# A change to a kernel

A Trainium2 kernel in Tile. Each change is traced through the code before it is run; then its result is given, and at the end why.

## The inputs

From the reference program:

~~~python
D_MODEL = 1024
BATCH = 1
SEQ = 1024
DEPTH = 2
CTX_LEN = 256
GRID_W = 64
NORM_EPS = 1e-6
D_MIX = D_MODEL
RG_WIDTH = D_MIX // 4
SSD_WIDTH = D_MIX // 4
DA_WIDTH = D_MIX - RG_WIDTH - SSD_WIDTH
RG_HEADS = 4
RG_BLOCK = RG_WIDTH // RG_HEADS
RG_CONV = 4
RG_C = 8.0
SSD_HEADDIM = 64
SSD_HEADS = SSD_WIDTH // SSD_HEADDIM
SSD_GROUPS = 2
SSD_STATE = 64
SSD_CONV = 4
SSD_CHUNK = 128
SSD_XBC = SSD_WIDTH + 2 * SSD_GROUPS * SSD_STATE
DA_HEADS = 4
DA_HEAD_DIM = DA_WIDTH // (2 * DA_HEADS)
DA_V_DIM = 2 * DA_HEAD_DIM
ROPE_BASE = 10000.0
Q_BLOCK = 128
D_FF = ((8 * D_MODEL + 3 * 256 - 1) // (3 * 256)) * 256
IN_SIZES = (RG_WIDTH, RG_WIDTH, SSD_WIDTH, SSD_XBC, 2 * SSD_HEADS, DA_WIDTH, DA_WIDTH, DA_HEADS * DA_V_DIM)
D_IN = sum(IN_SIZES)
IN_OFFSETS = tuple(int(v) for v in np.cumsum(IN_SIZES)[:-1])
kernel_name = "hybrid_rglru_ssd_diffattn_dit_block"
F32 = jnp.float32
~~~

The reference program's inputs, by name, type and shape:

~~~text
x: float32 [1, 1024, 1024]
c: float32 [1, 1024]
ctx: float32 [1, 256, 1024]
c_ctx: float32 [1024]
w_mod: float32 [2, 1024, 6144]
b_mod: float32 [2, 6144]
norm1_g: float32 [2, 1024]
w_in: float32 [2, 1024, 2824]
rg_conv_w: float32 [2, 4, 256]
rg_conv_b: float32 [2, 256]
rg_w_a: float32 [2, 2, 4, 64, 64]
rg_b_a: float32 [2, 2, 256]
rg_w_x: float32 [2, 2, 4, 64, 64]
rg_b_x: float32 [2, 2, 256]
rg_lambda: float32 [2, 2, 256]
ssd_conv_w: float32 [2, 4, 512]
ssd_conv_b: float32 [2, 512]
ssd_dt_bias: float32 [2, 2, 4]
ssd_a_log: float32 [2, 2, 4]
ssd_d: float32 [2, 4]
ssd_norm_g: float32 [2, 256]
da_lambda: float32 [2, 4, 64]
da_subln_g: float32 [2, 128]
w_out: float32 [2, 1024, 1024]
norm2_g: float32 [2, 1024]
w_gate: float32 [2, 1024, 2816]
w_up: float32 [2, 1024, 2816]
w_down: float32 [2, 2816, 1024]
final_norm_g: float32 [1024]
~~~

## The kernel

This version passes the check below. Parts that the changes do not touch are left out, as marked.

~~~python
import math
from contextlib import ExitStack
import concourse.bass as bass
import concourse.tile as tile
from concourse import mybir
from concourse._compat import with_exitstack
F32 = mybir.dt.float32
F32R = mybir.dt.float32r
AF = mybir.ActivationFunctionType
ALU = mybir.AluOpType
AX = mybir.AxisListType
P = 128
DM = 1024
KD = 8
NCX = 256
NLAT = 1024
T = NCX + NLAT
DEPTH = 2
DFF = 2816
# ... lines 20 to 25 stand in the diff
GAP = 3
LAT0 = NCX + GAP
PADW = NCX + GAP + NLAT + GAP
CVW = NCX + GAP + NLAT
SEGS = ((0, 0, 256), (256, LAT0, 512), (768, LAT0 + 512, 512))
R_BMOD, R_N1, R_N2, R_RCW, R_RCB, R_RBA, R_RBX, R_RLAM = 0, 48, 56, 64, 72, 74, 78, 82
R_SCW, R_SCB, R_SNG, R_SUB, NROW = 86, 102, 106, 108, 109
@with_exitstack
def kernel_body(ctx: ExitStack, tc: tile.TileContext, I, out, dbg=None):
    nc = tc.nc
    sy = nc.sync
# ... lines 37 to 40 left out
    const = ctx.enter_context(tc.tile_pool(name="const", bufs=1))
    wp = ctx.enter_context(tc.tile_pool(name="wp", bufs=1))
    tmp = ctx.enter_context(tc.tile_pool(name="tmp", bufs=6))
    uid = [0]
# ... lines 45 to 52 stand in the diff
        PS[0] = open_pool("ps", n, bass.MemoryType.PSUM)
    def close_banks():
        PS[0].release()
    def bank(shape):
        return PS[0].tile(shape, F32, tag="b", name=nm("b"))
    def t2k(shape, dt=F32):
        return tmp.tile(shape, dt, tag="t", name=nm("t"))
# ... lines 60 to 67 left out
    def split(hi, lo, src, lo_eng=None):
        act.copy(hi, src)
        (lo_eng or dve).tensor_tensor(lo, src, hi.bitcast(F32), ALU.subtract)
    def weave(dep, fill):
        need = 0
        for more in dep:
            need += more
            while need > 0:
                got = next(fill, None)
                if got is None:
                    break
                need -= got
    def run(gen):
        for _ in gen:
            pass
# ... lines 83 to 88 stand in the diff
            self.i = self.nd = self.ns = 0
        def add(self, parts, shape, eng=None, scale=None):
            self.specs.append((parts, shape, eng, scale))
        def dma(self):
            while self.nd < len(self.specs) and self.nd < self.ns + RAWB:
                parts, shape = self.specs[self.nd][:2]
                t = wp.tile(shape, F32, tag="raw", name=nm("wr"), bufs=RAWB)
                for dst, src in parts:
                    sy.dma_start(t if dst is None else t[dst], src)
                self.raw[self.nd] = t
                self.nd += 1
        def prepare(self, upto):
            while self.ns < min(upto, len(self.specs)):
                self.dma()
                _, shape, eng, scale = self.specs[self.ns]
                t = self.raw.pop(self.ns)
                hi = wp.tile(shape, F32R, tag="hi", name=nm("wh"), bufs=SPLB)
                lo = wp.tile(shape, F32R, tag="lo", name=nm("wl"), bufs=SPLB)
# ... lines 107 to 114 left out
        def get(self):
            self.prepare(self.i + 1)
            self.i += 1
            return self.out.pop(self.i - 1)
        def ahead(self, n=1):
            self.prepare(self.i + n)
    W = Weights()
    def cols(w, c0, n=P):
        return w[:, c0:c0 + n].rearrange("(k p) f -> p k f", p=P)
# ... lines 124 to 159 stand in the diff
    dve.memset(oh[:, 0, 0:64], 1.0)
# ... lines 161 to 215 stand in the diff
        act.activation(e, e, AF.Exp, scale=-1.0)
        dve.tensor_scalar(s, e, 2.0, None, ALU.add)
        dve.reciprocal(s, s)
        dve.tensor_tensor(s, s, e, ALU.mult)
        dve.tensor_tensor(s2, s, s, ALU.mult)
        dve.tensor_scalar(q, s2, 1.0 / 17, None, ALU.mult)
        for i in (15, 13, 11, 9, 7, 5, 3):
            dve.scalar_tensor_tensor(q, q, 1.0 / i, s2, ALU.add, ALU.mult)
# ... lines 224 to 248 stand in the diff
    cx = t2k([P, 16])
    dve.tensor_copy(cx, cps)
    cth = t2k([P, 16])
    act.activation(cth, cx, AF.Tanh, scale=0.5)
    dve.scalar_tensor_tensor(cth, cth, 1.0, cx, ALU.add, ALU.mult)
# ... lines 254 to 277 stand in the diff
        if k == 0:
            ADA[0] = PS[0].tile([P, 256], F32, tag="ada", name=nm("ada"), bufs=1)
        ps = ADA[0]
        for j in range(4):
            pe.matmul(ps[32 * j:32 * j + 32, :], cst[:, k, :], raw[:, j, :],
                      start=(k == 0), stop=(k == KD - 1), tile_position=(0, 32 * j))
# ... lines 284 to 302 left out
    def dram(shape, name):
        return tc.dram_tile(shape, F32, name=nm(name))
    def norm_add(acc, h, b, d):
        s0, n = BLK[b]
        if d == 0:
            act.activation(acc, h[:, d, s0:s0 + n], AF.Square)
        else:
# ... lines 310 to 339 stand in the diff
        return norm(h, b, lambda d: A1[l][:, v, d:d + 1], lambda d: sect(l, 0, b, d), x, acc, pl)
    def norm2(l, h, b, x, acc=None):
        v = 1 if b == "c" else 0
        return norm(h, b, lambda d: A2[l][:, v, d:d + 1], lambda d: sect(l, 3, b, d), x, acc)
    def new_x(xp, b):
        n = BLK[b][1]
        return (xp.tile([P, KD, n], F32R, tag="xh" + b, name=nm("xh")),
                xp.tile([P, KD, n], F32R, tag="xl" + b, name=nm("xl")))
    def proj(w, X, b):
        n = BLK[b][1]
        ps = bank([P, n])
# ... lines 351 to 354 left out
    def ptime(b):
        return BLK[b][1] * 24 * 0.417e-3
    def unit(X, blks, evac, done=None, ada=0):
# ... lines 358 to 366 left out
        act.activation(t, ps, AF.Tanh, scale=0.5)
        dve.scalar_tensor_tensor(dst, t, 1.0, ps, ALU.add, ALU.mult)
    for l in range(DEPTH):
        last = l == DEPTH - 1
# ... lines 371 to 386 left out
        for hd in range(4):
            wcol(w_in, C_K + hd * P, dve)
            wcol(w_in, C_Q + hd * P, None, 0.125)
        for b in ("ab" if last else "cab"):
            for d in range(KD):
                wcol(I["w_out"][l], d * P)
        for fp in range(NF // 2):
            for fi in range(2):
                wcol(I["w_gate"][l], (2 * fp + fi) * P)
                wcol(I["w_up"][l], (2 * fp + fi) * P)
# ... lines 397 to 422 stand in the diff
        half = par[l]["half"]
        ca = par[l]["ca"]
        ob = "ab" if last else "cab"
        mixD = [dram([P, T], "mix") for _ in range(8)]
        qD = [dram([P, T], "q") for _ in range(4)]
        kD = [dram([P, T], "k") for _ in range(4)]
# ... lines 429 to 438 stand in the diff
        for n_, s_ in (("raw", [P, 10, 8]), ("dt", [P, 10, 8]), ("a", [P, 10, 8]), ("ah", [P, 10, 8]), ("al", [P, 10, 8]),
# ... lines 440 to 448 stand in the diff
            pool.memset(pad[:, 2 + NCX:2 + NCX + GAP], 0.0)
            pool.memset(pad[:, PADW - 1:PADW], 0.0)
            def evac(b, ps):
                s0, n = BLK[b]
                o = 2 + (s0 if b == "c" else s0 + GAP)
# ... lines 454 to 461 left out
        RGS = {}
        def rgx_unit(ch):
            return conv_unit(lambda j: R_RCW + 2 * j + ch, R_RCB + ch, pt, lambda cv: RGS.__setitem__(("x", ch), cv), "xc")
        def rgg_unit(ch):
            G = rgt("G")
            RGS["g", ch] = G
            def evac(b, ps):
                s0, n = BLK[b]
                o = s0 if b == "c" else s0 + GAP
                act.activation(G[:, o:o + n], ps, AF.Gelu_apprx_tanh)
            return unit(X, ob, evac)
# ... lines 473 to 480 left out
        def z_unit(c2):
            def evac(b, ps):
                s0, n = BLK[b]
                zt = t2k([P, n])
                silu2(zt, ps)
                sy.dma_start(zD[:, c2, s0:s0 + n], zt)
            return unit(X, ob, evac)
        def rglru(ch):
            xc = RGS["x", ch]
            G = RGS["g", ch]
# ... lines 491 to 497 stand in the diff
                    bd[d, wi] = t
            H = []
            yield 4
            for d in range(2):
                R, IX, A, Q = rgt("R"), rgt("I"), rgt("A"), rgt("Q")
# ... lines 503 to 509 left out
                cc = 2 * d + ch
# ... lines 511 to 535 left out
        def v_half(hv):
            w4 = [W.get(), W.get()]
            n = 256 if hv else 264
            for j in range(10):
                b = "c" if j < 2 else ("a" if j < 6 else "b")
                o = j * P - BLK[b][0]
                ps = bank([P, n])
# ... lines 543 to 550 stand in the diff
                    dve.tensor_copy(dtp["raw"][:, j, :], ps[:, 256:264])
                else:
# ... lines 553 to 560 stand in the diff
        weave(rglru(0), f1 := lazy(*[(lambda c=c: xbc_unit(c)) for c in (2, 3, 0, 1)]))
# ... lines 562 to 568 stand in the diff
            def st(shape, tag, bufs=1, dt=F32, p=sp):
                return p.tile(shape, dt, tag=tag, name=nm(tag), bufs=bufs)
            dve.tensor_tensor(dtraw, dtraw, bc8[l][:, 0:1, :].to_broadcast([P, 10, 8]), ALU.add)
            softplus(dtv.rearrange("p j c -> p (j c)"), dtraw.rearrange("p j c -> p (j c)"), [P, 80])
            dve.tensor_tensor(adt, dtv, bc8[l][:, 1:2, :].to_broadcast([P, 10, 8]), ALU.mult)
            act.copy(adhr, adt)
            act.copy(adh, adhr.bitcast(F32))
# ... lines 576 to 589 stand in the diff
            pool.memset(Hent[64:128, 1, :], 0.0)
            XIN, XT, BWS, OTH = {}, {}, {}, {}
            def load_x(j):
                XIN[j] = st([P, 4, P], "xin", 4)
                sy.dma_start(XIN[j], xbcD[:, :, j * P:(j + 1) * P])
# ... lines 595 to 741 left out
        def qk_unit(hd, isq):
            dst = (qD if isq else kD)[hd]
            def evac(b, ps):
                s0, n = BLK[b]
                y = t2k([P, n])
                if b == "c":
                    act.copy(y, ps)
                else:
                    o = s0 - NCX
                    rt = t2k([P, n])
                    dve.stream_shuffle(rt, ps, [i ^ 16 for i in range(32)])
                    dve.tensor_tensor(y, ps, cosT[:, o:o + n], ALU.mult)
                    pool.tensor_tensor(rt, rt, sinT[:, o:o + n], ALU.mult)
# ... lines 755 to 761 stand in the diff
        sy.dma_start(cosT, I["k_rope"][:, 0, :])
# ... lines 763 to 806 stand in the diff
            return NCX if qb == 0 else T
# ... lines 808 to 847 stand in the diff
            if part == 0:
                HD["o", hd, qb] = bank([P, 256])
            op = HD["o", hd, qb]
# ... lines 851 to 906 stand in the diff
            s0, n = BLK[b]
            sy.dma_start(h[:, :, s0:s0 + n], hD[:, :, s0:s0 + n])
            mx = new_x(xp, b)
            for k in range(KD):
                mr = t2k([P, n])
# ... lines 912 to 914 left out
        def outproj(b, mx):
            s0, n = BLK[b]
            ACC[b] = None
            acc = None
# ... lines 919 to 929 stand in the diff
            mx = load_mix(b)
            g = outproj(b, mx)
            if pend is not None:
                next(g)
                weave(pend, g)
            run(g)
# ... lines 936 to 941 stand in the diff
                s0, n = BLK[b]
                g = proj(wg, X2, b)
                u = proj(wu, X2, b)
# ... lines 945 to 952 stand in the diff
                    adaln_step(96)
                yield 2 * ptime(b)
        def down(b, wd, acc=False):
# ... lines 956 to 972 stand in the diff
                g = gate_up(fi, ob)
                if pend is not None:
                    early = [next(g) for _ in range(len(ob) - 1)] if False else None
                    weave(pend, g_lim(g, len(ob) - 1))
                    pend = None
# ... lines 978 to 982 left out
            elif not last:
                X = {}
                for b in ob:
# ... lines 986 to 988 left out
                    run(g)
                    X[b] = new_x(xp, b)
                    if b == "c":
                        preload(LN_EXP)
                    pend = norm1(1, h, b, X[b], ACC[b])
# ... lines 994 to 999 stand in the diff
    gr = wp.tile([P, DM], F32, tag="raw", name=nm("gr"), bufs=RAWB)
    sy.dma_start(gr, I["final_norm_g"].partition_broadcast(P))
    for j in range(2, 10):
        ps2 = []
        ss = t2k([P, 4])
# ... lines 1005 to 1014 left out
        o = wp.tile([P, DM], F32, tag="hi" if j % 2 else "lo", name=nm("fo"), bufs=SPLB)
        for q in range(2):
            dve.scalar_tensor_tensor(o[:, 512 * q:512 * q + 512], ps2[q].rearrange("p a b -> p (a b)"), ss[:, 3:4],
                                     gr[:, 512 * q:512 * q + 512], ALU.mult, ALU.mult)
        sy.dma_start(out[0, (j - 2) * P:(j - 1) * P, :], o)
# ... lines 1020 to 1028 stand in the diff
def _shape_constants():
    import numpy as np
    f = np.float32
# ... lines 1032 to 1034 left out
    half = 32
# ... lines 1036 to 1043 left out
    rope = np.stack([np.concatenate([cos, cos]), np.concatenate([sin, sin])], axis=1)
# ... lines 1045 to 1063 left out
~~~

## The check

Each version is built for the chip and then run in the instruction-level simulator with its race detector on. The run must end, and the outputs must be finite and agree with the reference within bounds. A version can fail by a data race, a semaphore race, a deadlock, NaN or inf, wrong values, a read of memory that it has not written, or a refusal by the build. The simulator fills memory that was never written with NaN and refuses most reads of bytes that still belong to an earlier tile. Tile gives a tile its slot at its first write; tiles of one tag take their slots in the order in which the code first writes them, while other ready work may be reordered; a deadlock over slots is found when the kernel is built.

## Change 1, to the kernel above

~~~diff
--- before.py
+++ after.py
@@ -20,6 +20,7 @@
 NF = DFF // P
 EPS = 1e-6
 RAWB, SPLB, ADAB = 2, 3, 2
+TAILQ = 2
 BLK = {"c": (0, 256), "a": (256, 512), "b": (768, 512)}
 C_RGX, C_RGG, C_Z, C_XBC, C_DT, C_Q, C_K, C_V = 0, 256, 512, 768, 1280, 1288, 1800, 2312
 LN_EXP = "natural_log_exp_and_others"
@@ -45,8 +46,10 @@
     def nm(s):
         uid[0] += 1
         return f"{s}{uid[0]}"
-    def open_pool(name, bufs=1, space=None):
+    def open_pool(name, bufs=1, space=None, side=None):
         kw = {} if space is None else {"space": space}
+        if side is not None:
+            kw["side"] = side
         return tc.alloc_tile_pool(name=nm(name), bufs=bufs, reuse_waits="tile", **kw)
     PS = [None]
     def open_banks(n):
@@ -83,6 +86,15 @@
     def chain(*gens):
         for g in gens:
             yield from g
+    def alternate(*gens):
+        gens = list(gens)
+        while gens:
+            for g in list(gens):
+                got = next(g, None)
+                if got is None:
+                    gens.remove(g)
+                else:
+                    yield got
     class Weights:
         def __init__(self):
             self.specs, self.raw, self.out = [], {}, {}
@@ -124,36 +136,37 @@
     def preload(name):
         return tc.keep_in_program_order(act.preload_act_table_set(name))
     open_banks(7)
-    xp = open_pool("x")
-    hf = open_pool("hf")
+    hf = open_pool("hf", side="right")
     h = hf.tile([P, KD, T], F32, name=nm("h"))
+    st0 = open_pool("st0", side="right")
+    stx = open_pool("stx")
     XT0 = {}
     def load_in(i):
         src = I["ctx"][0, i * P:(i + 1) * P, :] if i < 2 else I["x"][0, (i - 2) * P:(i - 1) * P, :]
-        XT0[i] = wp.tile([P, DM], F32, tag=("hi", "lo")[i % 2], name=nm("xt"), bufs=SPLB)
+        XT0[i] = stx.tile([P, DM], F32, name=nm("xt"))
         sy.dma_start(XT0[i], src)
     def tr_in(i):
-        if i + 6 < 10:
-            load_in(i + 6)
         for q in range(2):
             ps = bank([P, 4, P])
             for j in range(4):
                 pe.transpose(ps[:, j, :], XT0[i][:, (4 * q + j) * P:(4 * q + j + 1) * P], ident)
             (dve.tensor_copy if q else act.copy)(h[:, 4 * q:4 * q + 4, i * P:(i + 1) * P], ps)
-    for i in range(4):
-        load_in(i)
+    load_in(0)
+    load_in(1)
     cr = const.tile([16, P], F32, name="cr")
+    ident = const.tile([P, P], F32, name="ident")
     act.dma_start(cr[0:8, :], I["c"].rearrange("o (k p) -> (o k) p", p=P))
     act.dma_start(cr[8:16, :], I["c_ctx"].rearrange("(k p) -> k p", p=P))
-    cm = const.tile([P, 4, P], F32, name="cm")
-    ident = const.tile([P, P], F32, name="ident")
     act.dma_start(ident, I["k_ident"])
-    act.dma_start(cm, I["k_masks"])
-    M_LE, M_GE, M_GT, M_LT = (cm[:, i, :] for i in range(4))
+    cm = const.tile([P, 2, P], F32, name="cm")
+    cm2 = t2k([P, 2, P])
+    act.dma_start(cm, I["k_masks"][:, 0:2, :])
+    act.dma_start(cm2, I["k_masks"][:, 2:4, :])
+    M_LE, M_GE = cm[:, 0, :], cm[:, 1, :]
     gtr = const.tile([P, P], F32R, name="gtr")
     ltr = const.tile([P, P], F32R, name="ltr")
     ohr = const.tile([P, 2, P], F32R, name="ohr")
-    oh = const.tile([P, 2, P], F32, name="oh")
+    oh = t2k([P, 2, P])
     ones = const.tile([P, P], F32, name="ones")
     epsc = const.tile([P, 1], F32, name="epsc")
     dve.memset(oh, 0.0)
@@ -161,55 +174,9 @@
     dve.memset(oh[:, 1, 64:128], 1.0)
     dve.memset(ones, 1.0)
     dve.memset(epsc, EPS)
-    act.copy(gtr, M_GT)
-    act.copy(ltr, M_LT)
+    act.copy(gtr, cm2[:, 0, :])
+    act.copy(ltr, cm2[:, 1, :])
     act.copy(ohr, oh)
-    prmT, bc8, dsk, nlam = [], [], [], []
-    for l in range(DEPTH):
-        pr = t2k([NROW, P])
-        def rows(r0, src):
-            n = src.shape[0]
-            act.dma_start(pr[r0:r0 + n, :], src)
-        rows(R_BMOD, I["b_mod"][l].rearrange("(r p) -> r p", p=P))
-        rows(R_N1, I["norm1_g"][l].rearrange("(r p) -> r p", p=P))
-        rows(R_N2, I["norm2_g"][l].rearrange("(r p) -> r p", p=P))
-        rows(R_RCW, I["rg_conv_w"][l].rearrange("j (r p) -> (j r) p", p=P))
-        rows(R_RCB, I["rg_conv_b"][l].rearrange("(r p) -> r p", p=P))
-        rows(R_RBA, I["rg_b_a"][l].rearrange("j (r p) -> (j r) p", p=P))
-        rows(R_RBX, I["rg_b_x"][l].rearrange("j (r p) -> (j r) p", p=P))
-        rows(R_RLAM, I["rg_lambda"][l].rearrange("j (r p) -> (j r) p", p=P))
-        rows(R_SCW, I["ssd_conv_w"][l].rearrange("j (r p) -> (j r) p", p=P))
-        rows(R_SCB, I["ssd_conv_b"][l].rearrange("(r p) -> r p", p=P))
-        rows(R_SNG, I["ssd_norm_g"][l].rearrange("(r p) -> r p", p=P))
-        rows(R_SUB, I["da_subln_g"][l].rearrange("(r p) -> r p", p=P))
-        ps = bank([P, P])
-        pe.transpose(ps[:, 0:NROW], pr, ident[0:NROW, 0:NROW])
-        t = const.tile([P, NROW], F32, name=nm("prm"))
-        dve.tensor_copy(t, ps[:, 0:NROW])
-        prmT.append(t)
-        b8 = const.tile([P, 2, 8], F32, name=nm("b8"))
-        act.dma_start(b8[:, 0, :], I["ssd_dt_bias"][l].rearrange("a h -> (a h)").partition_broadcast(P))
-        act.dma_start(b8[:, 1, :], I["ssd_a_log"][l].rearrange("a h -> (a h)").partition_broadcast(P))
-        act.activation(b8[:, 1, :], b8[:, 1, :], AF.Exp)
-        dve.tensor_scalar(b8[:, 1, :], b8[:, 1, :], -1.0, None, ALU.mult)
-        bc8.append(b8)
-        dk = const.tile([P, 2], F32, name=nm("dk"))
-        dsrc = I["ssd_d"][l].rearrange("(g h) -> h g", h=2)
-        for hh in range(2):
-            act.dma_start(dk[64 * hh:64 * hh + 64, :], dsrc[hh].partition_broadcast(64))
-        dsk.append(dk)
-        lam_init = 0.8 - 0.6 * math.exp(-0.3 * l)
-        lv = t2k([P, 4, 64])
-        act.dma_start(lv, I["da_lambda"][l].rearrange("a d -> (a d)").partition_broadcast(P).rearrange("p (a d) -> p a d", a=4))
-        lw = const.tile([P, 4], F32, name=nm("lw"))
-        pr2 = t2k([P, 2, 64])
-        dve.tensor_tensor(pr2[:, 0, :], lv[:, 0, :], lv[:, 1, :], ALU.mult)
-        dve.tensor_tensor(pr2[:, 1, :], lv[:, 2, :], lv[:, 3, :], ALU.mult)
-        dve.tensor_reduce(lw[:, 0:2], pr2, AX.X, ALU.add)
-        act.activation(lw[:, 0:2], lw[:, 0:2], AF.Exp)
-        dve.tensor_tensor(lw[:, 2:3], lw[:, 1:2], lw[:, 0:1], ALU.subtract)
-        dve.tensor_scalar(lw[:, 3:4], lw[:, 2:3], -lam_init, None, ALU.add)
-        nlam.append(lw[:, 3:4])
     def softplus(dst, x, shape):
         e, s, s2, q = (t2k(shape) for _ in range(4))
         dve.scalar_tensor_tensor(e, x, -1.0, x, ALU.mult, ALU.max)
@@ -224,25 +191,6 @@
         dve.scalar_tensor_tensor(q, q, 1.0, s, ALU.add, ALU.mult)
         dve.tensor_scalar(q, q, 2.0, None, ALU.mult)
         dve.scalar_tensor_tensor(dst, x, 0.0, q, ALU.max, ALU.add)
-    par = []
-    for l in range(DEPTH):
-        t = prmT[l]
-        d = {}
-        half = const.tile([P, NROW], F32, name=nm("hf"))
-        dve.tensor_scalar(half, t, 0.5, None, ALU.mult)
-        d["half"] = half
-        ca = const.tile([P, 2, 4], F32, name=nm("ca"))
-        nl = t2k([P, 4])
-        dve.tensor_scalar(nl, t[:, R_RLAM:R_RLAM + 4], -1.0, None, ALU.mult)
-        softplus(ca[:, 0, :], nl, [P, 4])
-        dve.tensor_scalar(ca[:, 1, :], ca[:, 0, :], 4.0, None, ALU.mult)
-        dve.tensor_scalar(ca[:, 0, :], ca[:, 0, :], -4.0, None, ALU.mult)
-        d["ca"] = ca
-        lam_init = 0.8 - 0.6 * math.exp(-0.3 * l)
-        gs = const.tile([P, 1], F32, name=nm("gs"))
-        dve.tensor_scalar(gs, t[:, R_SUB:R_SUB + 1], 1.0 - lam_init, None, ALU.mult)
-        d["gs"] = gs
-        par.append(d)
     cst = const.tile([P, KD, 32], F32, name="cst")
     cps = bank([P, 16])
     pe.transpose(cps, cr, ident[0:16, 0:16])
@@ -254,24 +202,25 @@
     dve.memset(cst, 0.0)
     for v in range(2):
         dve.tensor_scalar(cst[:, :, v:v + 1].rearrange("p k o -> p (k o)"), cth[:, 8 * v:8 * v + 8], 0.5, None, ALU.mult)
+    prmT, bc8, dsk, nlam = [], [], [], []
     modT = [const.tile([P, 2, 48], F32, name=nm("mod")) for _ in range(DEPTH)]
     A1 = [const.tile([P, 2, 8], F32, name=nm("A1")) for _ in range(DEPTH)]
     A2 = [const.tile([P, 2, 8], F32, name=nm("A2")) for _ in range(DEPTH)]
     ADA = {"dma": 0, "i": 0}
     ADA_STEPS = [(l, g, half, k) for l in range(DEPTH) for g in range(3) for half in range(2) for k in range(KD)]
-    def adaln_dma(upto):
+    def adaln_dma(upto, pl=None):
         while ADA["dma"] < min(upto, len(ADA_STEPS)):
             l, g, half, k = ADA_STEPS[ADA["dma"]]
-            t = wp.tile([P, 4, 256], F32, tag="ada", name=nm("aw"), bufs=ADAB)
+            t = (pl or wp).tile([P, 4, 256], F32, tag="ada", name=nm("aw"), bufs=12 if pl else ADAB)
             src = I["w_mod"][l][k * P:(k + 1) * P, 2048 * g:2048 * (g + 1)].rearrange("p (j n) -> p j n", j=4)
             sy.dma_start(t, src[:, :, 256 * half:256 * half + 256])
             ADA["w", ADA["dma"]] = t
             ADA["dma"] += 1
-    def adaln_step(upto):
+    def adaln_step(upto, pl=None):
         i = ADA["i"]
         if i >= upto:
             return
-        adaln_dma(i + ADAB)
+        adaln_dma(min(i + 12, 16) if pl else i + ADAB, pl)
         ADA["i"] += 1
         l, g, half, k = ADA_STEPS[i]
         raw = ADA.pop(("w", i))
@@ -310,30 +259,37 @@
             sq = t2k([P, n])
             act.activation(sq, h[:, d, s0:s0 + n], AF.Square)
             dve.tensor_tensor(acc, acc, sq, ALU.add)
-    def new_acc(b, pl=None):
-        tag = "nacc" if pl is None else "nacc" + b
-        return (pl or tmp).tile([P, BLK[b][1]], F32, tag=tag, name=nm("nacc"), bufs=1)
+    def new_acc(b):
+        return tmp.tile([P, BLK[b][1]], F32, tag="nacc", name=nm("nacc"), bufs=1)
     def norm(h, b, A, Sh, x, acc=None, pl=None):
         s0, n = BLK[b]
-        if acc is None:
-            acc = new_acc(b, pl)
-            for d in range(KD):
-                norm_add(acc, h, b, d)
-        yield 2.5
         ps = bank([P, n])
-        pe.matmul(ps, ones, acc, start=True, stop=True)
         if pl is None:
+            pe.matmul(ps, ones, acc, start=True, stop=True)
             rstd = tmp.tile([P, n], F32, tag="nrs", name=nm("nrs"), bufs=1)
         else:
-            rstd = acc
+            for d in range(KD):
+                sq = t2k([P, n])
+                act.activation(sq, h[:, d, s0:s0 + n], AF.Square)
+                pe.matmul(ps, ones, sq, start=(d == 0), stop=(d == KD - 1))
+            rstd = pl.tile([P, n], F32, name=nm("nrs")) if b == "b" else tmp.tile([P, n], F32, tag={"c": "nacc", "a": "nrs"}[b], name=nm("nrs"), bufs=1)
+            yield 0
         act.activation(rstd, ps, AF.Ln, scale=1.0 / DM, bias=epsc)
         act.activation(rstd, rstd, AF.Exp, scale=-0.5)
         yield 0
+        if callable(x):
+            x = x()
         for d in range(KD):
             t = t2k([P, n])
-            (dve if d % 3 == 1 else pool).tensor_tensor(t, h[:, d, s0:s0 + n], rstd, ALU.mult)
-            dve.tensor_scalar(t, t, A(d), Sh(d), ALU.mult, ALU.add)
-            split(x[0][:, d, :], x[1][:, d, :], t)
+            if d % 2:
+                dve.scalar_tensor_tensor(t, h[:, d, s0:s0 + n], A(d), rstd, ALU.mult, ALU.mult)
+                act.activation(x[0][:, d, :], t, AF.Identity, bias=Sh(d))
+                dve.scalar_tensor_tensor(x[1][:, d, :], t, Sh(d), x[0][:, d, :].bitcast(F32), ALU.add, ALU.subtract)
+            else:
+                pool.tensor_tensor(t, h[:, d, s0:s0 + n], rstd, ALU.mult)
+                act.activation(x[0][:, d, :], t, AF.Identity, scale=A(d), bias=Sh(d))
+                act.activation(t, t, AF.Identity, scale=A(d), bias=Sh(d))
+                dve.tensor_tensor(x[1][:, d, :], t, x[0][:, d, :].bitcast(F32), ALU.subtract)
             yield 1.2
     def norm1(l, h, b, x, acc=None, pl=None):
         v = 1 if b == "c" else 0
@@ -397,26 +353,106 @@
             for fi in range(2):
                 f = 2 * fp + fi
                 W.add([(None, I["w_down"][l][f * P:(f + 1) * P, :])], [P, DM])
-    for i in (4, 5):
+    hD = dram([P, KD, T], "hD")
+    prm_rows = [stx.tile([NROW, P], F32, name=nm("pr")) for _ in range(DEPTH)]
+    rows = ((R_BMOD, "b_mod", "(r p) -> r p"), (R_N1, "norm1_g", "(r p) -> r p"), (R_N2, "norm2_g", "(r p) -> r p"),
+            (R_RCW, "rg_conv_w", "j (r p) -> (j r) p"), (R_RCB, "rg_conv_b", "(r p) -> r p"),
+            (R_RBA, "rg_b_a", "j (r p) -> (j r) p"), (R_RBX, "rg_b_x", "j (r p) -> (j r) p"),
+            (R_RLAM, "rg_lambda", "j (r p) -> (j r) p"), (R_SCW, "ssd_conv_w", "j (r p) -> (j r) p"),
+            (R_SCB, "ssd_conv_b", "(r p) -> r p"), (R_SNG, "ssd_norm_g", "(r p) -> r p"), (R_SUB, "da_subln_g", "(r p) -> r p"))
+    small = [(l, *r) for l in range(DEPTH) for r in rows]
+    def load_row(n):
+        for _ in range(n):
+            if small:
+                l, r0, name, how = small.pop(0)
+                src = I[name][l].rearrange(how, p=P)
+                sy.dma_start(prm_rows[l][r0:r0 + src.shape[0], :], src)
+    for i in range(4):
+        adaln_dma(i + 1, stx)
+    for i in range(2, 6):
         load_in(i)
+        load_row(2)
+    for i in range(4, 12):
+        adaln_dma(i + 1, stx)
+        load_row(2)
+    def stats(b):
+        s0, n = BLK[b]
+        for i in range(s0 // P, (s0 + n) // P):
+            tr_in(i)
+        next(pend[b])
+        next(pend[b])
     preload(LN_EXP)
-    st0 = open_pool("st0")
-    X = {b: new_x(xp, b) for b in "cab"}
-    pend = {b: norm1(0, h, b, X[b], None, st0) for b in "cab"}
-    for i in range(10):
-        tr_in(i)
-        adaln_step(16)
-        if i > 3:
-            adaln_step(16)
-        if i in (1, 5, 9):
-            b = "cab"[(i - 1) // 4]
-            next(pend[b])
-            next(pend[b])
+    X = {}
+    pend = {b: norm1(0, h, b, lambda b=b: X[b], None, st0) for b in "cab"}
+    stats("c")
+    for _ in range(4):
+        adaln_step(16, stx)
+    stats("a")
+    for l in range(DEPTH):
+        ps = bank([P, P])
+        pe.transpose(ps[:, 0:NROW], prm_rows[l], ident[0:NROW, 0:NROW])
+        t = const.tile([P, NROW], F32, name=nm("prm"))
+        dve.tensor_copy(t, ps[:, 0:NROW])
+        prmT.append(t)
     while ADA["i"] < 16:
-        adaln_step(16)
-    hD = dram([P, KD, T], "hD")
+        adaln_step(16, stx)
+        if ADA["i"] == 8:
+            W.dma()
+            for i in range(6, 10):
+                load_in(i)
+    W.ahead()
+    stats("b")
     sy.dma_start(hD, h)
-    pend = chain(pend["c"], pend["a"], pend["b"])
+    stx.release()
+    xp = open_pool("x")
+    for b in "cab":
+        X[b] = new_x(xp, b)
+    run(pend["c"])
+    run(pend["a"])
+    for l in range(DEPTH):
+        b8 = const.tile([P, 2, 8], F32, name=nm("b8"))
+        act.dma_start(b8[:, 0, :], I["ssd_dt_bias"][l].rearrange("a h -> (a h)").partition_broadcast(P))
+        act.dma_start(b8[:, 1, :], I["ssd_a_log"][l].rearrange("a h -> (a h)").partition_broadcast(P))
+        act.activation(b8[:, 1, :], b8[:, 1, :], AF.Exp)
+        dve.tensor_scalar(b8[:, 1, :], b8[:, 1, :], -1.0, None, ALU.mult)
+        bc8.append(b8)
+        dk = const.tile([P, 2], F32, name=nm("dk"))
+        dsrc = I["ssd_d"][l].rearrange("(g h) -> h g", h=2)
+        for hh in range(2):
+            act.dma_start(dk[64 * hh:64 * hh + 64, :], dsrc[hh].partition_broadcast(64))
+        dsk.append(dk)
+        lam_init = 0.8 - 0.6 * math.exp(-0.3 * l)
+        lv = t2k([P, 4, 64])
+        act.dma_start(lv, I["da_lambda"][l].rearrange("a d -> (a d)").partition_broadcast(P).rearrange("p (a d) -> p a d", a=4))
+        lw = const.tile([P, 4], F32, name=nm("lw"))
+        pr2 = t2k([P, 2, 64])
+        dve.tensor_tensor(pr2[:, 0, :], lv[:, 0, :], lv[:, 1, :], ALU.mult)
+        dve.tensor_tensor(pr2[:, 1, :], lv[:, 2, :], lv[:, 3, :], ALU.mult)
+        dve.tensor_reduce(lw[:, 0:2], pr2, AX.X, ALU.add)
+        act.activation(lw[:, 0:2], lw[:, 0:2], AF.Exp)
+        dve.tensor_tensor(lw[:, 2:3], lw[:, 1:2], lw[:, 0:1], ALU.subtract)
+        dve.tensor_scalar(lw[:, 3:4], lw[:, 2:3], -lam_init, None, ALU.add)
+        nlam.append(lw[:, 3:4])
+    par = []
+    for l in range(DEPTH):
+        t = prmT[l]
+        d = {}
+        half = const.tile([P, NROW], F32, name=nm("hf"))
+        dve.tensor_scalar(half, t, 0.5, None, ALU.mult)
+        d["half"] = half
+        ca = const.tile([P, 2, 4], F32, name=nm("ca"))
+        nl = t2k([P, 4])
+        dve.tensor_scalar(nl, t[:, R_RLAM:R_RLAM + 4], -1.0, None, ALU.mult)
+        softplus(ca[:, 0, :], nl, [P, 4])
+        dve.tensor_scalar(ca[:, 1, :], ca[:, 0, :], 4.0, None, ALU.mult)
+        dve.tensor_scalar(ca[:, 0, :], ca[:, 0, :], -4.0, None, ALU.mult)
+        d["ca"] = ca
+        lam_init = 0.8 - 0.6 * math.exp(-0.3 * l)
+        gs = const.tile([P, 1], F32, name=nm("gs"))
+        dve.tensor_scalar(gs, t[:, R_SUB:R_SUB + 1], 1.0 - lam_init, None, ALU.mult)
+        d["gs"] = gs
+        par.append(d)
+    pend = pend["b"]
     for l in range(DEPTH):
         last = l == DEPTH - 1
         pt = prmT[l]
@@ -429,10 +465,6 @@
         vD = dram([T, 512], "v")
         xbcD = dram([P, 4, T], "xbc")
         zD = dram([P, 2, T], "z")
-        run(pend)
-        if l == 0:
-            st0.release()
-        hf.release()
         dtp = {}
         ada0 = 48 if l == 0 else 0
         dtpool = open_pool("dt")
@@ -440,9 +472,9 @@
                        ("w", [P, 2, 10, 4]), ("dec", [P, 10, 4])):
             dtp[n_] = dtpool.tile(s_, F32, name=nm("dt" + n_))
         adhr = dtpool.tile([P, 10, 8], F32R, name=nm("adhr"))
-        rg = open_pool("rg")
+        rgp = [open_pool("rg0"), None]
         def rgt(tag, bufs=1, w=CVW):
-            return rg.tile([P, w], F32, tag=tag, name=nm(tag), bufs=bufs)
+            return rgp[0 if tag in ("pad", "xc", "G") else 1].tile([P, w], F32, tag=tag, name=nm(tag), bufs=bufs)
         def conv_unit(wcol, bcol, cw, then, tag="cv"):
             pad = rgt("pad", 1, PADW)
             pool.memset(pad[:, 0:2], 0.0)
@@ -491,7 +523,7 @@
             bd = {}
             for d in range(2):
                 for wi, wn in enumerate(("rg_w_a", "rg_w_x")):
-                    t = rg.tile([P, P], F32, name=nm("bd"), tag=f"bd{d}{wi}")
+                    t = rgt(f"bd{d}{wi}", 1, P)
                     pool.memset(t, 0.0)
                     for hh in range(2):
                         sy.dma_start(t[64 * hh:64 * hh + 64, 64 * hh:64 * hh + 64], I[wn][l, d, 2 * ch + hh])
@@ -543,8 +575,7 @@
                 for k in range(KD):
                     mm3(ps, X[b][0][:, k, o:o + P], X[b][1][:, k, o:o + P],
                         w4[k // 4][0][:, k % 4, :], w4[k // 4][1][:, k % 4, :], k == 0, k == KD - 1)
-                if j in (2, 5):
-                    W.ahead(j // 3 + 1)
+                W.ahead()
                 vt = t2k([P, 256])
                 act.copy(vt, ps[:, 0:256])
                 if hv == 0:
@@ -553,8 +584,13 @@
                     adaln_step(ada0)
                 sy.dma_start(vD[j * P:(j + 1) * P, 256 * hv:256 * hv + 256], vt)
                 yield 2.65
-        run(rgx_unit(0))
-        run(rgg_unit(0))
+        u = alternate(rgx_unit(0), rgg_unit(0))
+        weave(pend, g_lim(u, 4))
+        run(u)
+        if l == 0:
+            st0.release()
+        hf.release()
+        rgp[1] = open_pool("rg1")
         def lazy(*fs):
             for f in fs:
                 yield from f()
@@ -562,7 +598,7 @@
         run(f1)
         run(rgx_unit(1))
         run(rgg_unit(1))
-        weave(rglru(1), f2 := lazy(lambda: v_half(0), lambda: z_unit(0)))
+        weave(rglru(1), f2 := lazy(lambda: v_half(0), lambda: z_unit(0), lambda: z_unit(1)))
         run(f2)
         dtraw, dtv, adt, adh, adl, wdt, dec = (dtp[k] for k in ("raw", "dt", "a", "ah", "al", "w", "dec"))
         def ssd(sp):
@@ -576,14 +612,14 @@
             dve.tensor_tensor(adl, adt, adh, ALU.subtract)
             yield 5
             pw = bank([P, 2, 10, 4])
-            pe.matmul(pw[:, 0], M_GT, adt[:, :, 0:4], start=True, stop=True)
-            pe.matmul(pw[:, 1], M_LT, adt[:, :, 4:8], start=True, stop=True)
+            pe.matmul(pw[:, 0], gtr.bitcast(F32), adt[:, :, 0:4], start=True, stop=True)
+            pe.matmul(pw[:, 1], ltr.bitcast(F32), adt[:, :, 4:8], start=True, stop=True)
             act.activation(wdt, pw, AF.Exp)
             for d in range(2):
                 dve.tensor_tensor(wdt[:, d], wdt[:, d], dtv[:, :, 4 * d:4 * d + 4], ALU.mult)
             pd = bank([P, 10, 4])
-            pe.matmul(pd, oh[:, 0, :], adt[:, :, 0:4], start=True, stop=False)
-            pe.matmul(pd, oh[:, 1, :], adt[:, :, 4:8], start=False, stop=True)
+            pe.matmul(pd, ohr.bitcast(F32)[:, 0, :], adt[:, :, 0:4], start=True, stop=False)
+            pe.matmul(pd, ohr.bitcast(F32)[:, 1, :], adt[:, :, 4:8], start=False, stop=True)
             act.activation(dec, pd, AF.Exp)
             Hent = st([P, 10, 256], "He")
             pool.memset(Hent[0:64, 0, :], 0.0)
@@ -755,7 +791,8 @@
                     dve.tensor_tensor(y, y, rt, ALU.add)
                 sy.dma_start(dst[:, s0:s0 + n], y)
             yield from unit(X, "ab" if (isq and last) else "cab", evac, None, ada0)
-        rg.release()
+        rgp[1].release()
+        rgp[0].release()
         rope = open_pool("rope")
         cosT = rope.tile([P, NLAT], F32, name=nm("cos"))
         sinT = rope.tile([P, NLAT], F32, name=nm("sin"))
@@ -763,44 +800,45 @@
         sy.dma_start(sinT, I["k_rope"][:, 1, :])
         sp = open_pool("ssd")
         preload(LN_EXP)
-        f3 = lazy(lambda: z_unit(1), lambda: v_half(1), *[(lambda a=a, q=q: qk_unit(a, q)) for a in range(4) for q in (False, True)])
+        qk_units = [(lambda a=a, q=q: qk_unit(a, q)) for a in range(4) for q in (False, True)]
+        f3 = lazy(lambda: v_half(1), *qk_units[:-TAILQ])
         weave(ssd(sp), f3)
         run(f3)
         sp.release()
-        rope.release()
-        dtpool.release()
-        xp.release()
-        close_banks()
-        at = open_pool("att")
-        sps = open_pool("sps", 2, bass.MemoryType.PSUM)
-        open_banks(2)
-        def att(shape, tag, bufs=1, dt=F32):
-            return at.tile(shape, dt, tag=tag, name=nm(tag), bufs=bufs)
+        at0 = open_pool("att0", side="right")
+        AT = {}
+        def att(shape, tag, bufs=1, dt=F32, pl=None):
+            return (pl or AT[1]).tile(shape, dt, tag=tag, name=nm(tag), bufs=bufs)
+        AT[0] = at0
         HD = {}
         def prep(hd):
             q0 = NCX if last else 0
             def load_k():
-                kr = att([P, 2, T], "raw")
+                kr = att([P, 2, T], "raw", pl=at0)
                 src = kD[hd].rearrange("(c p) t -> p c t", p=64)
                 sy.dma_start(kr[0:64], src)
                 sy.dma_start(kr[64:128], src)
-                HD[hd] = dict(kr=kr, kh=att([P, 2, T], "kh", 2, F32R), kl=att([P, 2, T], "kl", 2, F32R))
+                HD[hd] = dict(kr=kr, kh=att([P, 2, T], "kh", 1, F32R, AT[hd % 2]), kl=att([P, 2, T], "kl", 1, F32R, AT[hd % 2]))
             def split_k(c):
                 split(HD[hd]["kh"][:, c, :], HD[hd]["kl"][:, c, :], HD[hd]["kr"][:, c, :], pool)
             def load_q():
-                qr = att([P, 2, T], "raw")
+                qr = att([P, 2, T], "raw", pl=at0)
                 src = qD[hd][:, q0:T].rearrange("(c p) t -> p c t", p=64)
                 sy.dma_start(qr[0:64, :, q0:T], src)
                 sy.dma_start(qr[64:128, :, q0:T], src)
-                vt = att([P, 10, P], "v", 2)
+                vt = att([P, 10, P], "v", 1, F32, AT[hd % 2])
                 sy.dma_start(vt, vD[:, hd * P:(hd + 1) * P].rearrange("(j p) d -> p j d", p=P))
-                HD[hd].update(qr=qr, vt=vt, qs=att([P, 2, T], "qs", 2, F32R))
+                HD[hd].update(qr=qr, vt=vt, qs=att([P, 2, T], "qs", 1, F32R, AT[hd % 2]))
             def split_q(c):
                 qr, qs = HD[hd]["qr"], HD[hd]["qs"]
                 act.copy(qs[:, c, q0:T], qr[:, c, q0:T])
                 pool.tensor_tensor(qs[64:128, c, q0:T], qr[64:128, c, q0:T], qs[64:128, c, q0:T].bitcast(F32), ALU.subtract)
             return [load_k, lambda: split_k(0), lambda: split_k(1), load_q, lambda: split_q(0), lambda: split_q(1)]
-        units = [(hd, qb, qt) for hd in range(4) for qb in range(1 if last else 0, 5) for qt in range(2)]
+        units = []
+        for hd in range(4):
+            units += [(hd, qb, qt) for qb in range(1, 5) for qt in range(2)]
+            if not last:
+                units.append((hd, 0, 1))
         per = len(units) // 4
         U = {}
         def nkey(qb):
@@ -808,40 +846,55 @@
         def qk(i, c):
             hd, qb, qt = units[i]
             D = HD[hd]
-            tq = qb * 256 + qt * P
             nk = nkey(qb)
-            s = sps.tile([P, nk], F32, tag="s", name=nm("s"))
-            for k0 in range(0, nk, 512):
-                n = min(512, nk - k0)
-                pe.matmul(s[:, k0:k0 + n], D["qs"][:, c, tq:tq + P], D["kh"][:, c, k0:k0 + n], start=True, stop=False)
-                pe.matmul(s[:, k0:k0 + n], D["qs"][:, c, tq:tq + P], D["kl"][:, c, k0:k0 + n], start=False, stop=True)
             if c == 0:
-                U[i] = dict(m=att([P, 2], "m", 3), l=att([P, 2], "l", 3), p=[])
+                U[i] = dict(m=att([P, 4], "m", 3), l=att([P, 4], "l", 3), p=[])
             u = U[i]
-            dve.tensor_reduce(u["m"][:, c:c + 1], s, AX.X, ALU.max, negate=True)
-            p = att([P, nk], "p", 6)
-            act.activation(p, s, AF.Exp, bias=u["m"][:, c:c + 1], accum_out=u["l"][:, c:c + 1])
-            u["p"].append(p)
+            if qb == 0:
+                if c == 1:
+                    return
+                parts = [(t, cc, t * P) for t in range(2) for cc in range(2)]
+            else:
+                parts = [(qt, c, qb * 256 + qt * P)]
+            n = len(parts)
+            s = sps.tile([P, n, nk], F32, tag="s", name=nm("s"))
+            for a, (_, cc, tq) in enumerate(parts):
+                for k0 in range(0, nk, 512):
+                    w = min(512, nk - k0)
+                    pe.matmul(s[:, a, k0:k0 + w], D["qs"][:, cc, tq:tq + P], D["kh"][:, cc, k0:k0 + w], start=True, stop=False)
+                    pe.matmul(s[:, a, k0:k0 + w], D["qs"][:, cc, tq:tq + P], D["kl"][:, cc, k0:k0 + w], start=False, stop=True)
+            dve.tensor_reduce(u["m"][:, c:c + n], s, AX.X, ALU.max, negate=True)
+            pt_ = {cc: att([P, n // 2 * nk if n > 1 else nk], *(("p1", 3) if cc else ("p0", 4))) for cc in {cc for _, cc, _ in parts}}
+            for a, (_, cc, _) in enumerate(parts):
+                p = pt_[cc][:, a // 2 * nk:(a // 2 + 1) * nk]
+                act.activation(p, s[:, a, :], AF.Exp, bias=u["m"][:, c + a:c + a + 1], accum_out=u["l"][:, c + a:c + a + 1])
+                u["p"].append(p)
+        def weigh(i):
+            u = U[i]
+            n = len(u["p"])
+            dve.reciprocal(u["l"][:, 0:n], u["l"][:, 0:n])
+            for a in range(1, n, 2):
+                p = u["p"][a]
+                pool.tensor_scalar(p, p, u["l"][:, a:a + 1], nlam[l], ALU.mult, ALU.mult)
         def combine(i):
             u = U[i]
-            p0, p1 = u["p"]
-            dve.reciprocal(u["l"], u["l"])
-            dve.tensor_tensor(u["l"][:, 1:2], u["l"][:, 1:2], nlam[l], ALU.mult)
-            pool.tensor_scalar(p1, p1, u["l"][:, 1:2], 1.0, ALU.mult, ALU.mult)
-            dve.scalar_tensor_tensor(p0, p0, u["l"][:, 0:1], p1, ALU.mult, ALU.add)
+            for a in range(0, len(u["p"]), 2):
+                p0, p1 = u["p"][a:a + 2]
+                dve.scalar_tensor_tensor(p0, p0, u["l"][:, a:a + 1], p1, ALU.mult, ALU.add)
         def trans(i, g):
             hd, qb, qt = units[i]
             nch = nkey(qb) // P
             j0, j1 = 4 * g, min(4 * g + 4, nch)
             if j0 >= nch:
                 return
-            if qt == 0 and g == 0:
+            if (qt == 0 or qb == 0) and g == 0:
                 HD["w", hd, qb] = att([P, 10, 256], "wT", 2)
             wT = HD["w", hd, qb]
-            ps = bank([P, j1 - j0, P])
-            for j in range(j0, j1):
-                pe.transpose(ps[:, j - j0, :], U[i]["p"][0][:, j * P:(j + 1) * P], ident)
-            (dve.tensor_copy if g == 2 else act.copy)(wT[:, j0:j1, qt * P:(qt + 1) * P], ps)
+            for t, p in zip((0, 1) if qb == 0 else (qt,), U[i]["p"][0::2]):
+                ps = bank([P, j1 - j0, P])
+                for j in range(j0, j1):
+                    pe.transpose(ps[:, j - j0, :], p[:, j * P:(j + 1) * P], ident)
+                (dve.tensor_copy if g == 2 else act.copy)(wT[:, j0:j1, t * P:(t + 1) * P], ps)
         def pv(i, part):
             hd, qb, _ = units[i]
             nch = nkey(qb) // P
@@ -851,56 +904,84 @@
             for j in range(nch // 2 * part, nch // 2 * (part + 1)):
                 pe.matmul(op, HD[hd]["vt"][:, j, :], HD["w", hd, qb][:, j, :], start=(j == 0), stop=(j == nch - 1))
             if part == 1:
-                o = t2k([P, 256])
+                o = att([P, 256], "o", 3)
                 dve.tensor_copy(o, op)
-                sq = t2k([P, 256])
+                HD["o", hd, qb] = o
+        def subln(i, part):
+            hd, qb, _ = units[i]
+            o = HD["o", hd, qb]
+            if part == 0:
+                sq = att([P, 256], "sq", 2)
                 pool.tensor_tensor(sq, o, o, ALU.mult)
-                HD["o", hd, qb] = (o, sq)
-        def subln(i):
-            hd, qb, _ = units[i]
-            o, sq = HD["o", hd, qb]
-            sp_ = bank([P, 256])
-            pe.matmul(sp_, ones, sq, start=True, stop=True)
-            rs = t2k([P, 256])
-            act.activation(rs, sp_, AF.Ln, scale=1.0 / P, bias=epsc)
-            act.activation(rs, rs, AF.Exp, scale=-0.5)
+                HD["s", hd, qb] = sq
+                return
+            if part == 1:
+                sp_ = bank([P, 256])
+                pe.matmul(sp_, ones, HD["s", hd, qb], start=True, stop=True)
+                rs = att([P, 256], "rs", 2)
+                act.activation(rs, sp_, AF.Ln, scale=1.0 / P, bias=epsc)
+                act.activation(rs, rs, AF.Exp, scale=-0.5)
+                HD["r", hd, qb] = rs
+                return
+            rs = HD["r", hd, qb]
             dve.scalar_tensor_tensor(o, o, par[l]["gs"], rs, ALU.mult, ALU.mult)
             sy.dma_start(mixD[4 + hd][:, qb * 256:(qb + 1) * 256], o)
-        for f in prep(0):
+        todo = prep(0)
+        for _ in lazy(*qk_units[-TAILQ:]):
+            if todo:
+                todo.pop(0)()
+        for f in todo:
             f()
+        rope.release()
+        dtpool.release()
+        xp.release()
+        close_banks()
+        AT[1] = open_pool("att1")
+        sps = open_pool("sps", 2, bass.MemoryType.PSUM)
+        open_banks(2)
+        preload(LN_EXP)
         todo = []
         nu = len(units)
-        for s in range(nu + 5):
+        def isu(i):
+            return 0 <= i < nu
+        def second(i):
+            return isu(i) and units[i][2] == 1
+        for s in range(nu + 7):
             if s < nu and s % per == 0 and units[s][0] < 3:
                 todo = prep(units[s][0] + 1)
-            isu = lambda i: 0 <= i < nu
-            second = lambda i: isu(i) and units[i][2] == 1
-            if second(s - 4):
-                subln(s - 4)
-            if isu(s - 2):
-                trans(s - 2, 0)
+            if isu(s - 3):
+                trans(s - 3, 0)
+            if isu(s - 1):
+                weigh(s - 1)
+            if second(s - 5):
+                subln(s - 5, 0)
             if isu(s):
                 qk(s, 0)
-            if isu(s - 1):
-                combine(s - 1)
             if isu(s - 2):
-                trans(s - 2, 1)
-            if second(s - 3):
-                pv(s - 3, 0)
+                combine(s - 2)
+            if isu(s - 3):
+                trans(s - 3, 1)
+            if second(s - 4):
+                pv(s - 4, 0)
             if isu(s):
                 qk(s, 1)
-            if isu(s - 2):
-                trans(s - 2, 2)
-            if second(s - 3):
-                pv(s - 3, 1)
+            if isu(s - 3):
+                trans(s - 3, 2)
+            if second(s - 4):
+                pv(s - 4, 1)
+            if second(s - 5):
+                subln(s - 5, 1)
+            if second(s - 6):
+                subln(s - 6, 2)
             if todo:
                 todo.pop(0)()
-        at.release()
+        AT[1].release()
+        at0.release()
         close_banks()
         sps.release()
         open_banks(7)
         xp = open_pool("x")
-        hf = open_pool("hf")
+        hf = open_pool("hf", side="right")
         h = hf.tile([P, KD, T], F32, name=nm("h"))
         ACC = {}
         def load_mix(b):
@@ -919,11 +1000,11 @@
             for d in range(KD):
                 w = W.get()
                 ps = proj(w, mx, b)
+                yield ptime(b)
                 dve.scalar_tensor_tensor(h[:, d, s0:s0 + n], ps, sect(l, 2, b, d), h[:, d, s0:s0 + n], ALU.mult, ALU.add)
                 if acc is None:
                     acc = ACC[b] = new_acc(b)
                 norm_add(acc, h, b, d)
-                yield ptime(b)
         X2 = {}
         pend = None
         for b in ob:
@@ -936,6 +1017,7 @@
             X2[b] = new_x(xp, b)
             pend = norm2(l, h, b, X2[b], ACC[b])
         hid = {}
+        hp = open_pool("hid", side="right")
         def gate_up(fi, blks):
             wg, wu = W.get(), W.get()
             for b in blks:
@@ -945,8 +1027,8 @@
                 s = t2k([P, n])
                 silu2(s, g)
                 dve.scalar_tensor_tensor(s, s, 0.5, u, ALU.mult, ALU.mult)
-                hh = hf.tile([P, n], F32R, tag=f"hh{fi}{b}", name=nm("hh"))
-                hl = hf.tile([P, n], F32R, tag=f"hl{fi}{b}", name=nm("hl"))
+                hh = hp.tile([P, n], F32R, tag=f"hh{fi}{b}", name=nm("hh"))
+                hl = hp.tile([P, n], F32R, tag=f"hl{fi}{b}", name=nm("hl"))
                 split(hh, hl, s)
                 hid[fi, b] = (hh, hl)
                 if not last:
@@ -956,17 +1038,17 @@
             s0, n = BLK[b]
             for d in range(KD):
                 ps = bank([P, n])
-                if d in (2, 5):
-                    W.ahead(d // 3 + 1)
+                if d == 2:
+                    W.ahead()
                 for fi in range(2):
                     mm3(ps, wd[fi][0][:, d * P:(d + 1) * P], wd[fi][1][:, d * P:(d + 1) * P],
                         hid[fi, b][0], hid[fi, b][1], fi == 0, fi == 1)
+                yield ptime(b) / 4
                 dve.scalar_tensor_tensor(h[:, d, s0:s0 + n], ps, sect(l, 5, b, d), h[:, d, s0:s0 + n], ALU.mult, ALU.add)
                 if acc:
                     if d == 0:
                         ACC[b] = new_acc(b)
                     norm_add(ACC[b], h, b, d)
-                yield ptime(b) / 4
         for fp in range(NF // 2):
             end = fp == NF // 2 - 1
             for fi in range(2):
@@ -994,6 +1076,7 @@
             else:
                 for b in ob:
                     run(down(b, wd))
+        hp.release()
         if not last:
             hD = dram([P, KD, T], "hD")
             sy.dma_start(hD, h)
@@ -1020,9 +1103,23 @@
     hf.release()
     xp.release()
     close_banks()
+    in_order(tc, ("Pool",))
+def in_order(tc, engines):
+    info = mybir.DependencyInfo(mybir.DependencyClass.NoSync, mybir.DependencyReason.DATA)
+    prev = {}
+    for i in list(tc.nc.cur_bb.bb.instructions):
+        e = str(i.engine).split(".")[-1]
+        if e not in engines or "Tile" in type(i).__name__:
+            continue
+        if e in prev:
+            tc.add_manual_dep(i, prev[e], info, reason="program order")
+        prev[e] = i.name
 def g_lim(g, n):
     for _ in range(n):
-        yield next(g)
+        got = next(g, None)
+        if got is None:
+            return
+        yield got
 _INS = ['x', 'c', 'ctx', 'c_ctx', 'w_mod', 'b_mod', 'norm1_g', 'w_in', 'rg_conv_w', 'rg_conv_b', 'rg_w_a', 'rg_b_a',
         'rg_w_x', 'rg_b_x', 'rg_lambda', 'ssd_conv_w', 'ssd_conv_b', 'ssd_dt_bias', 'ssd_a_log', 'ssd_d',
         'ssd_norm_g', 'da_lambda', 'da_subln_g', 'w_out', 'norm2_g', 'w_gate', 'w_up', 'w_down', 'final_norm_g']
~~~

### Trace

1. Hunks in order.
 - `TAILQ`, `open_pool(side=)`, `alternate`: helpers.
 - Input stage: `hf` and `st0` go right. A new left pool `stx` holds ten untagged `xt` tiles, tag "ada" with bufs 12, and `prm_rows`. `xp` opens after `stx`.
 - `cm` is halved; `cm2` and `oh` become "t" tiles.
 - Parameter blocks move later. `norm` is rewritten: squares are summed in PSUM, and rstd sits in "nacc"/"nrs"/st0.
 - The first norm of block b is woven into `alternate(rgx_unit(0), rgg_unit(0))`. The `rg` pool is split.
 - `z_unit(1)` joins f2; two qk units become a tail that overlaps `prep(0)`.
 - Attention: `att0`/`att1` pools, tags p0 (4) and p1 (3), a fused qb 0, a deeper pipeline.
 - Yields move in `outproj` and `down`; an `hp` pool appears; `in_order` chains Pool.

2. Are all input bytes written before they are read? `load_in(0..1)`, then 2..5, then 6..9 when `ADA["i"] == 8`; `stats("b")` transposes 6..9 after that. `load_row(2)` runs 4 + 8 = 12 times, which is 24 rows, and `small` has 2 × 12 = 24 entries. `ident` is loaded before any transpose. Every row of `prm_rows` has a writer.

3. The ada ring: twelve DMAs come first. At i=0, `min(i + 12, 16)` loads nothing; at i=1 step 12 takes step 0's slot, whose matmuls are already in the code. The last, at i=4, loads step 15. Later steps use `wp` from 16. Mod finalisation first falls at k=7, i=7; four steps run before `prmT.append` and the fifth comes after, so `prmT` exists by then.

4. `norm` with `pl`: two `next` calls reach the yield after `Exp`. rstd sits in "nacc" (c), "nrs" (a) and st0 (b), one slot each; c and a finish by `run(pend["c"])` and `run(pend["a"])` before another tile takes those tags. `x = x()` then finds `X[b]`, created after `stx.release()`. Odd d: t = h·A·rstd, hi = t+Sh, lo = (t+Sh)−hi. Even d rescales t in place only after hi has read it. The arithmetic matches.

5. Could the weave read `X["b"]` early in layer 1? There `rgg_unit` uses `ob = "ab"`, while rgx appears to take c, a, b. The alternation gives rgx c, rgg a, rgx a, rgg b, so the fourth trip allowed by `g_lim(u, 4)` is on block b. How many trips are drawn, if `unit` yields `ptime(b)`? pend yields 0 and then 8 × 1.2 = 9.6. Fills are 2.56, 5.12, 5.12 = 12.8. The third fill is drawn at the seventh 1.2 and leaves need at −4.4; the eighth makes −3.2. Only three trips run, so rgg b is traced after pend. In layer 0 four trips are c, c, a, a. The inside of `unit` is left out; on the printed rates `yield 1.2` closes this.

6. Weight order: rgx takes the first weight and rgg the second, as before; v0, z0, z1, v1 also keep their order. Two live plus one from `W.ahead()` make SPLB = 3. `v_half` holds two and repeats `ahead`, which prepares one and then does nothing.

7. `rgt` before `rgp[1]` exists: `rgx_unit(0)` and `rgg_unit(0)` visibly need pad, xc and G, all in rg0. Other conv lines are left out.

8. Space at rg0, in bytes, rounded to 32: const about 8864; wp 8×4224 + 2×4096 = 41984; tmp 16384; xp 81920; hf 40960; st0 2048; dt 2400; rg0 3×5152 = 15456. The sum is 210016, against about 208 KiB. It fits.

9. Attention: base 67232. att0: five parts, 4×10240 + 5120 = 46080. att1: 35840 + m/l 192 + p 7×5120 = 35840 + wT 20480 + o/sq/rs 7168 = 99520. The sum is 212832, against about 208 KiB. This is very tight; the printed tiles fit. The tail stage with xp, dt, rope and att0 is 205824. PSUM: `sps` 2×3 banks plus 2 makes 8.

10. Ring counts in attention. p0: at trip s `qk(s,0)` takes a slot while s−1, s−2 and s−3 live, four of four. p1: for qb 0 it is first written in `qk(s,0)` with s−1 and s−2 alive, three of three. l: s, s−1, s−2, three of three. wT: pair (6,7) is read by `pv` at trip 11, when unit 8 takes the other slot; unit 9 at trip 12 takes the freed one. o: units 7, 8, 10 are written at 11, 12, 14 and read last at 13, 14, 16, at most two alive. rs: at trip 13 units 7 and 8, two of two.

11. Head buffers: `prep(hd+1)` reuses `AT[(hd+1) % 2]`, which head hd−1 used. Its v tile is loaded by the fourth pop, at s = hd·per+3, at the end of the trip. The last `pv` of head hd−1 has index hd·per−1 = s−4, in the same trip but earlier in the code. The v tag has one slot in that pool, so the load waits for that `pv`, the old tile's last use. Units per head are 9 (or 8 when last) against 6 pops. `prep(0)` reads head 0, whose units are in f3; the tail is head 3.

12. Fused qb 0: parts are t0c0, t0c1, t1c0, t1c1; the l columns a=0..3 match `u["p"]`. Two 256-column groups share a bank, but each finishes before the next `start`, so the cleared bits the Trainium skill describes for `first_mm` touch only finished sums. The last trip, nu+6, serves `subln(nu-1, 2)`.

13. `in_order` forces Pool into code order. Can that meet a slot cycle? In code order each ring above frees its slot before the next first write. In `outproj` the yield now precedes `new_acc`, so after `next(g)` pend's `pe.matmul(ps, ones, acc)` comes before the new "nacc" write. The same holds for `down`, as far as printed. No cycle is visible.

14. Operands: `gtr.bitcast(F32)` and `ohr.bitcast(F32)` hold 0 and 1, exact; Pool's new operands are all SBUF. Pool releases go rg1, rg0; rope, dt, xp on the left; st0, hf and hp, hf on the right.

15. Weighing: no fault follows from printed lines. The riskiest access is the layer-1 read of `X["b"]` by the alternated rgg unit, held back by the 9.6 of demand against 12.8 of supply; next is the tight space in attention. A pass is forecast, with the build's space check as the main remaining risk.

Verdict before the run: it passes the check (chance of passing: 76 in 100).

### Result

The version passed the check.

## Why change 1 passed

A near version produced NaN or inf:

~~~text
NonfiniteError: b76_334 has 2944 nan elements, 21.100917431192663%
~~~

From that version to this one:

~~~diff
--- before.py
+++ after.py
@@ -372,5 +372,5 @@
     for i in range(2, 6):
         load_in(i)
-        load_row(1)
+        load_row(2)
     for i in range(4, 12):
         adaln_dma(i + 1, stx)
@@ -401,5 +401,4 @@
             for i in range(6, 10):
                 load_in(i)
-                load_row(1)
     W.ahead()
     stats("b")
~~~

The place most easily broken is the parameter staging. `pe.transpose(ps[:, 0:NROW], prm_rows[l], ident[0:NROW, 0:NROW])` reads all 109 rows, and this change separates that read from the row DMAs, which now pop from `small`. It holds because `load_row(2)` runs 4 + 8 = 12 times before `stats("c")`, emptying the 2 × 12 = 24 entries ahead of both transposes in the code.

The near version queued 4 × 1 + 8 × 2 = 20 entries before the transposes. Its last four came from `load_row(1)` in the `ADA["i"] == 8` loop, which stands after them. Those four are layer 1's R_SCW, R_SCB, R_SNG and R_SUB: rows 86 to 108, or 16 + 4 + 2 + 1 = 23. The message fits exactly: 23 × 128 = 2944 and 23/109 = 21.1009%. The name `b76_334` carries the bank prefix "b", so it is likely layer 1's transpose output.

The deciding rule comes from the code and the simulator's stated NaN fill: Tile orders a read after writes issued earlier in the code, so a DMA written later cannot supply it. In the kernel before the change, every `rows(...)` call stood directly before its layer's transpose.

On a chip. No chip run of this version is shown, and a pass in the simulator leaves that open.

The trace in hindsight. Step 2 decided it with 4 + 8 = 12 calls, 24 rows and 24 entries, all correct. The close of step 12 is false but harmless: `second(s - 6)` reaches unit nu-1 at trip nu+5, so `subln(nu-1, 2)` runs there, and the last trip, nu+6, does nothing. Step 2's close, "Every row of `prm_rows` has a writer", is true but incomplete: the near version also gives every row a writer, four of them after the transpose. The order was left unstated there.

The result settles step 9's tight space for the build, step 5's read of `X["b"]` and step 13's slot order, as far as this build and simulator run go. Steps 3 (finalisation at k=7), 5 (inside of `unit`), 7 (conv lines) and 14 (mask values) rested partly on left-out lines.

To carry over. When a change moves staged row loads into a queue drained in several loops, count the entries drained before the first read of the staging tile, not merely the total drained; later loads do not fill an earlier read.
